# A change to a kernel

A Trainium2 kernel in raw Bass. Each change is traced through the code before it is run; then its result is given, and at the end why.

## The inputs

From the reference program:

~~~python
D_MODEL = 1024
BATCH = 1
SEQ = 512
DEPTH = 2
N_MIXERS = 2
N_REC_LAYERS = (DEPTH + 1) // 2
N_ATT_LAYERS = DEPTH // 2
EPS = 1e-6
D_RNN = D_MODEL
RG_BLOCKS = 4
RG_BW = D_RNN // RG_BLOCKS
CONV_W = 4
RG_C = 8.0
H_ATT = 16
D_QK = 64
D_V = 64
D_LAT = 128
H_IDX = 8
D_IDX = 64
TOPK_MAX = 256
Q_BLOCK = 128
ATT_SCALE = D_QK ** -0.5
IDX_W_SCALE = (H_IDX ** -0.5) * (D_IDX ** -0.5)
ATT_IN_SPLITS = [H_ATT * D_QK,
                 H_ATT * D_QK + D_LAT,
                 H_ATT * D_QK + D_LAT + H_IDX * D_IDX,
                 H_ATT * D_QK + D_LAT + H_IDX * D_IDX + D_IDX]
ATT_IN_DIM = ATT_IN_SPLITS[-1] + H_IDX
NUM_BUCKETS = 32
MAX_DISTANCE = 128
MAX_EXACT = NUM_BUCKETS // 2
D_FF = 4 * D_MODEL
DEPTH_2 = 1
GLA_HEADS = 4
GLA_KEY_DIM = D_MODEL // 2
GLA_VALUE_DIM = D_MODEL
GLA_HEAD_K = GLA_KEY_DIM // GLA_HEADS
GLA_HEAD_V = GLA_VALUE_DIM // GLA_HEADS
GATE_RANK = 16
GATE_NORMALIZER = 16.0
CHUNK = 64
POOL_GROUPS = 4
POOL_WIDTH = D_MODEL // 2
def setup_inputs(seed=0):
    out = dict(first_inputs(seed))
    for name, value in second_inputs(seed + 1).items():
        if name != "x":
            out[name + "_2"] = value
    return out
def setup_inputs(seed=0):
    import zlib
    import numpy as np
    out = dict(_drawn_inputs(seed))
    spreads = {}
    factors = {'rec_b_a': 8.0,
     'rec_b_x': 8.0,
     'att_kv_norm_g': 8.0,
     'rel_bias': 2.812,
     'b_decay_fwd_2': 4.916,
     'b_decay_bwd_2': 4.915,
     'gla_norm_2': 3.555,
     'pool_scale_2': 2.723,
     'norm_ffn_2': 2.672}
    for name, (base, spread) in spreads.items():
        noise = np.random.default_rng([zlib.crc32(name.encode()), seed]).standard_normal(out[name].shape)
        drawn = base * np.exp(spread * noise) if base else spread * noise
        out[name] = __import__('jax').numpy.asarray(drawn.astype(out[name].dtype))
    for name, factor in factors.items():
        out[name] = (out[name] * factor).astype(out[name].dtype)
    return out
~~~

## The kernel

This version passes the check below. Parts that the changes do not touch are left out, as marked.

~~~python
import concourse.bass as bass
from concourse import mybir
from contextlib import ExitStack
import numpy as np
F = mybir.dt.float32
R = mybir.dt.float32r
BF = mybir.dt.bfloat16
U32 = mybir.dt.uint32
ALU = mybir.AluOpType
ACT = mybir.ActivationFunctionType
KB = 1024
S = 512
# ... lines 13 to 16 left out
    def add(self, *labels):
        for label in labels:
            assert label not in self.slot, label
            self.slot[label] = len(self.slot)
# ... lines 21 to 23 left out
    def bank(self, label):
        return self.banks[self.place(label)[0]]
# ... lines 26 to 28 left out
    def full(self, label):
        b, k = self.place(label)
        return self.filled[b], k + 1
    def free(self, label):
        b, k = self.place(label)
        return self.emptied[b], k + 1
    def put(self, label):
        return self.filled[self.place(label)[0]], 1
    def take(self, label):
        return self.emptied[self.place(label)[0]], 1
class Steps:
    def __init__(self, sem):
        self.sem, self.n = sem, 0
    def inc(self):
        self.n += 1
        return self.sem, 1
    def now(self):
        return self.sem, self.n
# ... lines 47 to 57 left out
def program(nc, I, out, scratch):
    ctx = ExitStack()
    def sem(name):
        return ctx.enter_context(nc.semaphore(name))
# ... lines 62 to 73 left out
    X = at("X", o_x, [128, 8, S])
    Ahi = at("Ahi", o_ahi, [128, 8, S], R)
    Alo = at("Alo", o_alo, [128, 8, S], R)
    stage = [at("stage", o_stage + i * 8 * KB, [128, 8, 256]) for i in range(2)]
    whi = [at("whi", o_whi + i * 8 * KB, [128, 8, 256], R) for i in range(2)]
    wlo = [at("wlo", o_wlo + i * 8 * KB, [128, 8, 256], R) for i in range(2)]
# ... lines 80 to 90 left out
    def pool(name, kb, shape, dt=F):
        return at(name, o_pool + kb * KB, shape, dt)
    def f32(ap):
        return ap.bitcast(F)
    ident = const("ident", [128, 128])
    identb = const("identb", [128, 128], BF)
    ones = const("ones", [128, 128])
    onesc = const("onesc", [128, 1])
    epsc = const("epsc", [128, 1])
    cols = const("cols", [128, 153])
    maskf = const("maskf", [128, 128])
    maskb = const("maskb", [128, 128])
    half = const("half", [128, 16])
# ... lines 104 to 111 left out
    ring = Ring(banks[:6], [sem(f"s_full{i}") for i in range(6)], [sem(f"s_free{i}") for i in range(6)])
# ... lines 113 to 126 left out
    units, u_of, u_end, on_pool = [], {}, {}, set()
# ... lines 128 to 130 left out
        u_of[label] = len(units)
# ... lines 132 to 137 left out
    ain, wo = I["att_w_in"][0, :, :], I["att_w_o"][0, :, :]
# ... lines 139 to 166 left out
    for label, n0 in ((("Q", 0), Q0), (("K", 0), K0), (("V", 0), V0), (("V", 1), V0 + 256), (("Q", 1), Q0 + 256), (("R", 0), R0),
                      (("K", 1), K0 + 256), (("R", 1), R0 + 256), (("GA", 0), GA0), (("V", 2), V0 + 512), (("R", 2), R0 + 512),
                      (("GA", 1), GA0 + 256), (("V", 3), V0 + 768), (("R", 3), R0 + 768), (("GA", 2), GA0 + 512), (("GA", 3), GA0 + 768)):
# ... lines 170 to 175 left out
    for g in range(3):
        if g < 2:
            plan_ffn(g + 1)
# ... lines 179 to 185 stand in the diff
        loaded[u % 2] += 16 * len(pieces)
        t_load.append(loaded[u % 2])
# ... lines 188 to 198 left out
    def ring_mlp(l):
        blocks(("up", l, 0), 8, [("root", l)])
        for g in range(4):
# ... lines 202 to 208 stand in the diff
        ring.add(*[("ga", n, g, j) for g in range(2) for j in range(2)])
        u_end["ga", n // 2 * 2] = ("ga", n, 1, 1)
    blocks(("gate",), 8)
# ... lines 212 to 219 left out
    for m in range(8):
# ... lines 221 to 223 left out
        u_end["q", m // 2] = ("q", m)
# ... lines 225 to 237 stand in the diff
    ring_mlp(1)
# ... lines 239 to 286 left out
    blocks(("fd", 2), 6)
# ... lines 288 to 305 stand in the diff
    s_mix, s_yh, s_yl = sem("s_mix"), sem("s_yh"), sem("s_yl")
# ... lines 307 to 309 left out
    s_kkd, s_csq, s_c = (sem(n) for n in ("s_kkd", "s_csq", "s_c"))
# ... lines 311 to 317 stand in the diff
    s_std, s_var, s_x2, s_sz = sem("s_std"), sem("s_var"), sem("s_x2"), sem("s_sz")
# ... lines 319 to 323 left out
    s_ft, s_fgate, s_fu = sem("s_ft"), sem("s_fgate"), sem("s_fu")
# ... lines 325 to 331 stand in the diff
    XC = pool("XC", 0, [128, 8, S])
# ... lines 333 to 335 left out
    TR = pool("TR", 64, [128, 8, S])
    U = pool("U", 32, [128, 8, S])
    YSh, YSl = pool("YSh", 16, [128, 8, S], R), pool("YSl", 32, [128, 8, S], R)
    tmp = [pool("tmp", 80 + 2 * i, [128, S]) for i in range(6)]
# ... lines 340 to 353 left out
    pT = [pool("pT", 98 + 2 * i, [128, 4, 128]) for i in range(4)]
# ... lines 355 to 363 left out
    stat = pool("stat", 93.75, [128, 8, 4])
# ... lines 365 to 397 left out
    tiles = [(j, h) for j in range(4) for h in range(16)]
# ... lines 399 to 413 left out
    def scored(dot):
        j, h = dot
# ... lines 416 to 421 stand in the diff
        j = tiles[i][0]
        return (pt[i % 8] if j else pt0[i % 8])[:, 0:(j + 1) * 128]
    def x_there(k):
        return s_xin[k if k < 2 else k // 2 + 1], 16
    def whole(u):
        return max(k.stop for k, _, _ in units[u]), max(n.stop for _, n, _ in units[u])
    def sync_program(e):
# ... lines 429 to 449 left out
        load_x(4, 6, 2)
# ... lines 451 to 456 stand in the diff
        for j in range(4):
# ... lines 458 to 463 left out
    def gpsimd_program(e):
        def lo(u):
            s = u % 2
            nk, n = whole(u)
            e.wait_ge(s_hi, u + 1)
            e.tensor_tensor(lo_of(u)[:, 0:nk, 0:n], stage[s][:, 0:nk, 0:n], f32(hi_of(u)[:, 0:nk, 0:n]), ALU.subtract).then_inc(s_lo[s], 1)
        def square(fill, m, ready):
            n = SQ[fill] + m
            e.wait_ge(*ready)
            if m == 0:
                e.tensor_tensor(sqa[:, :], X[:, m, :], X[:, m, :], ALU.mult).then_inc(s_sq, 1)
            else:
                e.wait_ge(s_sq, n)
                e.tensor_tensor(sqt[:, :], X[:, m, :], X[:, m, :], ALU.mult).then_inc(s_pstep, 1)
                pstep[0] += 1
                e.wait_ge(s_pstep, pstep[0])
                e.tensor_tensor(sqa[:, :], sqa[:, :], sqt[:, :], ALU.add).then_inc(s_sq, 1)
# ... lines 481 to 483 left out
        e.memset(ones[:, :], 1.0).then_inc(s_const, 1)
        e.memset(onesc[:, :], 1.0).then_inc(s_const, 1)
        e.memset(epsc[:, :], 1e-6).then_inc(s_const, 1)
        e.wait_ge(s_const, CONST["ident0"])
        e.affine_select(out=ident[:, :], in_=ident[:, :], compare_op=ALU.not_equal, fill=1.0, base=0,
                        pattern=[[-1, 128]], channel_multiplier=1).then_inc(s_const, 1)
# ... lines 490 to 501 stand in the diff
            return e.affine_select(out=view, in_=view, compare_op=op, fill=0.0, base=first,
                                   pattern=[[step, view.shape[1]]], channel_multiplier=mult)
        e.wait_ge(s_const, CONST["maskf0"])
        keep(maskf[:, :], ALU.is_ge, -1, 1, 0).then_inc(s_const, 1)
        e.wait_ge(s_const, CONST["maskf1"])
        keep(maskf[:, 64:128], ALU.is_ge, 1, 0, -64).then_inc(s_const, 1)
# ... lines 508 to 576 left out
        lo(53)
# ... lines 578 to 583 stand in the diff
        e.wait_ge(s_osl, 8)
        for m in range(8):
            square("mlp1", m, ring.free(("wo", m)))
# ... lines 587 to 639 left out
    def tensor_program(e):
        def begin(label):
            sem_, n = ring.before(label)
            if n:
                e.wait_ge(sem_, n)
            return ring.bank(label)
        def take_unit(label):
            u = u_of[label]
            e.wait_ge(s_lo[u % 2], u // 2 + 1)
            return u
        def three(ps, hi, lo, rh, rl, first, last):
            e.matmul(ps, hi, rh, start=first, stop=False)
            e.matmul(ps, hi, rl, start=False, stop=False)
            return e.matmul(ps, lo, rh, start=False, stop=last)
        def product(label, s, c0_, hi, lo, nk=8, k0=0, ka=0, width=128, ready=None, n0=0):
            ps = begin(label)
            for k in range(nk):
                if ready is not None:
                    e.wait_ge(ready, n0 + ka + k + 1)
                i = three(ps[0:width, :], hi_of(s)[:, k0 + k, c0_:c0_ + width], lo_of(s)[:, k0 + k, c0_:c0_ + width],
                          hi[:, ka + k, :], lo[:, ka + k, :], k == 0, k == nk - 1)
            i.then_inc(*ring.put(label))
        def gemm(name, n, hi, lo, ready, n0, nk=8, hook=None, first=0):
            for m in range(first, first + n):
                if m % 2 == 0:
                    s = take_unit((*name, m // 2))
                product((*name, m), s, m % 2 * 128, hi, lo, nk=nk, ready=ready if m == first else None, n0=n0)
                if m == 1 and hook:
                    hook()
        def transposes(label, parts, ident_=ident):
# ... lines 670 to 673 left out
        def root(label, fill):
            ps = begin(label)
            e.wait_ge(s_sq, SQ[fill] + 8)
            e.matmul(ps[:, :], ones[:, :], sqa[:, :], start=True, stop=True).then_inc(*ring.put(label))
        e.wait_ge(s_const, CONST["ident"])
        def turn_identity(n):
# ... lines 680 to 685 stand in the diff
                e.wait_ge(s_lo_a, k // 2 + 1)
            else:
                take_unit(("xr", 0))
            e.wait_ge(s_alo, k + 1)
            for m in range(2):
                i = three(first[m][:, :], whi[0][:, k, m * 128:(m + 1) * 128], wlo[0][:, k, m * 128:(m + 1) * 128], Ahi[:, k, :], Alo[:, k, :], k == 0, k == 7)
                if k == 7:
# ... lines 693 to 701 stand in the diff
            for g in range(2):
                for j in range(2):
# ... lines 704 to 710 stand in the diff
                ps = ring.bank(("ro", m)) if half else begin(("ro", m))
                for k in range(4 * half, 4 * half + 4):
                    if m == 0:
                        e.wait_ge(s_yl, k + 1)
                    i = three(ps[:, :], hi_of(s)[:, k, m % 2 * 128:m % 2 * 128 + 128], lo_of(s)[:, k, m % 2 * 128:m % 2 * 128 + 128],
# ... lines 716 to 722 stand in the diff
                if g < 3:
                    gemm(("up", l, g + 1), 8, Ahi, Alo, None, 0)
                gemm(("dn", l, g), 8, Hhi[g % 2], Hlo[g % 2], s_hlo, 32 * l + 8 * g)
# ... lines 726 to 733 left out
        ps = begin("wit")
# ... lines 735 to 738 left out
        ps = begin("cn")
        e.wait_ge(s_csq, 1)
        e.matmul(ps[:, :], ones[:, :], cvar[:, :], start=True, stop=True).then_inc(*ring.put("cn"))
        def dots_of(group):
            for label in group:
                _, j, h = label
# ... lines 745 to 772 left out
        for c in range(8):
            ps = begin(("K", c))
            e.matmul(ps[:, :], ukT[:, c, :], cT[:, :], start=True, stop=True).then_inc(*ring.put(("K", c)))
        def values_of(j, i):
            ps = begin(("val", j, i))
            if j == 0 and i == 0:
# ... lines 779 to 790 stand in the diff
                if j == 0:
# ... lines 792 to 802 stand in the diff
            g, c = t // 4, t % 4
            if t % 4 == 0 and g >= 2:
                e.wait_ge(s_osl, g - 1)
# ... lines 806 to 809 left out
# ... lines 810 to 816 stand in the diff
            if m % 2 == 0 and half == 0:
                take_unit(("wo", m // 2))
            s = u_of["wo", m // 2]
            ps = ring.bank(("wo", m)) if half else begin(("wo", m))
            for k in range(4 * half, 4 * half + 4):
                i = three(ps[:, :], hi_of(s)[:, k, m % 2 * 128:m % 2 * 128 + 128], lo_of(s)[:, k, m % 2 * 128:m % 2 * 128 + 128],
# ... lines 823 to 847 stand in the diff
        gemm(("wo",), 4, OSh, OSl, None, 0, first=4)
        mlp(1)
        s = take_unit("lr")
# ... lines 851 to 853 left out
        ps = begin("ss")
        e.wait_ge(s_tsp, 14)
        e.matmul(ps[:, :], ones[:, :], sqa[:, :], start=True, stop=True).then_inc(*ring.put("ss"))
        ps = begin("ss2")
# ... lines 858 to 862 left out
        ps = begin("rt")
# ... lines 864 to 991 left out
        def last_product(m, half):
            label, s, cols = ("fd", 2, m), u_of["fd", 2, 3], slice(256 * half, 256 * half + 256)
# ... lines 994 to 1035 left out
        for j in (2, 3):
            turn_y(7, j).then_inc(*ring.put(("y", 1, j)))
    def scalar_program(e):
        st = Steps(s_act)
        def hi(u):
# ... lines 1041 to 1047 stand in the diff
            e.activation(Ahi[:, m, :], X[:, m, :], ACT.Identity, scale=gc).then_inc(s_ahi, 1)
        def std_of(label, n):
            e.wait_ge(*ring.full(label))
            e.activation(std[:, :], ring.bank(label)[:, :], ACT.Sqrt, bias=epsc[:, 0:1], scale=1.0 / n).then_inc(*ring.take(label))
# ... lines 1052 to 1070 left out
        first_weights(3, s_w[0], s_hi)
# ... lines 1072 to 1082 stand in the diff
        e.activation(spl[:, 16:24], c1("lam", 0, 8), ACT.Abs).then_inc(s_spl, 1)
        e.wait_ge(s_spl, 1)
# ... lines 1085 to 1110 stand in the diff
            e.wait_ge(*ring.free(("ga", c // 2, 0, c % 2)))
            if c > 1:
                e.wait_ge(s_w1, c - 1)
            e.activation(tmp[2 + c % 2][:, :], TR[:, c, :], ACT.Tanh, bias=spl[:, 8 + c:9 + c], scale=spl[:, 8 + c:9 + c]).then_inc(s_dec, 1)
            e.wait_ge(s_dec, 2 * c + 1)
            e.activation(TR[:, c, :], TR[:, c, :], ACT.Exp, bias=spl[:, c:c + 1], scale=spl[:, c:c + 1]).then_inc(s_dec, 1)
        def gelu(m):
            e.wait_ge(*ring.free(("gate", m)))
            e.activation(G[:, m, :], G[:, m, :], ACT.Gelu_apprx_tanh).then_inc(s_gelu, 1)
        def y_high(c):
# ... lines 1121 to 1137 stand in the diff
        gelu(0)
        gelu(1)
        gelu(2)
        hi(9)
        for step, c in ((y_high, 0), (gelu, 3), (y_high, 1), (gelu, 4), (y_high, 2)):
            step(c)
        hi(10)
# ... lines 1145 to 1154 stand in the diff
                if m == 4:
                    e.wait_ge(*ring.full(("ro", 5)))
# ... lines 1157 to 1193 left out
        def weighted(group):
            for label in group:
                _, j, h = label
# ... lines 1197 to 1231 left out
        def exponent(i):
            j, h = tiles[i]
            p = p_of(i)
            e.wait_ge(*ring.free(("s", i)))
            e.activation(p, p, ACT.Exp, bias=stat[:, i % 8, 0:1], scale=-1.0, accum_out=stat[:, i % 8, 1:2]).then_inc(s_exp, 1)
# ... lines 1237 to 1263 stand in the diff
            if what == "e":
                e.wait_ge(*ring.free(("wo", m)))
# ... lines 1266 to 1360 left out
        for h in range(4):
# ... lines 1362 to 1371 left out
                gate_tanh(h - 1)
# ... lines 1373 to 1387 stand in the diff
                copy_v(h + 1)
# ... lines 1389 to 1391 left out
        for what, m in product_order(8):
# ... lines 1393 to 1409 left out
        for what, m in product_order(4):
# ... lines 1411 to 1414 left out
        for what, m in product_order(8):
# ... lines 1416 to 1455 left out
        def scaled_y(n, m, half):
            cols = slice(256 * half, 256 * half + 256)
# ... lines 1458 to 1474 left out
    def vector_program(e):
        st = Steps(s_dve)
        def lo(u):
            if u in on_pool:
                return
            s = u % 2
            nk, n = whole(u)
            e.wait_ge(s_hi, u + 1)
            e.tensor_tensor(lo_of(u)[:, 0:nk, 0:n], stage[s][:, 0:nk, 0:n], f32(hi_of(u)[:, 0:nk, 0:n]), ALU.subtract).then_inc(s_lo[s], 1)
# ... lines 1484 to 1492 left out
        def root(label, fill):
            e.wait_ge(*ring.free(label))
            e.reciprocal(rstd[:, :], std[:, :]).then_inc(s_rstd, 1)
            e.wait_ge(s_rstd, RSTD[fill])
# ... lines 1497 to 1516 left out
        e.wait_ge(s_hi_b, 1)
# ... lines 1518 to 1528 stand in the diff
        def shifted(m):
# ... lines 1530 to 1533 left out
        for m in range(8):
# ... lines 1535 to 1550 left out
            e.wait_ge(*ring.free(("xr", m)))
            e.wait_ge(s_tap, m + 1)
            for k in range(1, 4):
                i = e.scalar_tensor_tensor(x, p[:, k:k + S], c1("convw", 8 * k + m), x, ALU.mult, ALU.add)
# ... lines 1555 to 1562 stand in the diff
            for c in blocks_:
                e.wait_ge(*ring.free(("ga", c // 2, 1, c % 2)))
                e.scalar_tensor_tensor(XC[:, c, :], tmp[c % 2][:, :], 1.0, XC[:, c, :], ALU.add, ALU.mult).then_inc(s_v, 1)
        def bound(*blocks_):
            for c in blocks_:
                e.wait_ge(s_dec, 2 * c + 2)
                e.tensor_tensor(tmp[4][:, :], TR[:, c, :], TR[:, c, :], ALU.mult).then_inc(s_a2, 1)
                e.wait_ge(s_a2, c + 1)
                e.scalar_tensor_tensor(U[:, c, :], tmp[4][:, :], 1.0, tmp[2 + c % 2][:, :], ALU.add, ALU.mult).then_inc(s_w1, 1)
                e.wait_ge(s_w1, c + 1)
# ... lines 1573 to 1584 left out
        def y_low(*blocks_):
            for c in blocks_:
                e.wait_ge(s_yh, c + 1)
                e.tensor_tensor(YSl[:, c, :], XC[:, c, :], f32(YSh[:, c, :]), ALU.subtract).then_inc(s_yl, 1)
# ... lines 1589 to 1607 stand in the diff
        mix(0)
# ... lines 1609 to 1629 left out
        lo(11)
# ... lines 1631 to 1641 stand in the diff
                e.wait_ge(*ring.free(("ro", m)))
                scaled_lo("mlp0", m, c1("mlp0", m))
# ... lines 1644 to 1702 left out
        def rounds():
            for j in (1, 2, 3):
# ... lines 1705 to 1707 left out
                for i in range(16):
# ... lines 1709 to 1714 stand in the diff
        search = rounds()
        for m in range(8):
            scale_out(QT[:, m, :], ("q", m))
# ... lines 1718 to 1724 stand in the diff
            nk = (j + 1) * 128
            p, s4, label = p_of(i), stat[:, i % 8, :], ("s", i)
# ... lines 1727 to 1733 left out
            e.tensor_tensor_reduce(out=p, in0=ring.bank(label)[:, 0:nk], in1=GB[:, h, 127 + 128 * j::-1], scale=-1.0, scalar=3.0e38,
                                   op0=ALU.add, op1=ALU.min, accum_out=s4[:, 0:1]).then_inc(*ring.take(label))
        def over_sum(i):
            e.wait_ge(s_exp, i + 1)
# ... lines 1738 to 1745 stand in the diff
            e.wait_ge(s_osh, g + 1)
            e.tensor_tensor(OSl[:, c0_:c0_ + 4, rows], banks[6 + g % 2][:, :].rearrange("p (c q) -> p c q", c=4), f32(OSh[:, c0_:c0_ + 4, rows]),
                            ALU.subtract).then_inc(s_osl, 1)
        def copy_values(j):
# ... lines 1750 to 1776 stand in the diff
                lo(u_of["wo", m] + 1)
            if what == "e":
                add_x(("wo", m), m)
                e.wait_ge(*ring.free(("wo", m)))
# ... lines 1781 to 1895 left out
        for h in range(4):
# ... lines 1897 to 1920 left out
# ... lines 1921 to 1929 stand in the diff
# ... lines 1930 to 1936 left out
        for what, m in product_order(8):
# ... lines 1938 to 1947 left out
        for what, m in product_order(4):
# ... lines 1949 to 1984 left out
        for what, m in product_order(4):
# ... lines 1986 to 1990 left out
        for what, m in product_order(8):
# ... lines 1992 to 2029 left out
        def last_x(n, m, half):
            cols = slice(256 * half, 256 * half + 256)
# ... lines 2032 to 2060 left out
_INS = ["rec_w_in", "rec_w_a", "rec_w_x", "rec_w_out", "att_w_in", "att_w_uk", "att_w_uv", "att_w_o", "rel_bias", "mlp_w_up", "mlp_w_down",
        "w_in_2", "w_decay_up_fwd_2", "w_decay_up_bwd_2", "w_branch_gla_2", "w_pool_group_2", "w_out_2", "w_ffn_in_2", "w_ffn_out_2"]
def tables():
# ... lines 2064 to 2067 left out
    onehot = (np.arange(32)[:, None] == bucket[None, :]).astype(np.float32)
# ... lines 2069 to 2074 left out
def kernel(**inputs):
# ... lines 2076 to 2080 left out
    arrays, args = {}, {}
# ... lines 2082 to 2088 stand in the diff
    out = nc.dram_tensor("out", (1, 512, 1024), _mybir.dt.float32, kind="ExternalOutput").ap()
# ... lines 2090 to 2093 left out
~~~

## The check

Each version is built for the chip and then run in the instruction-level simulator with its race detector on. The run must end, and the outputs must be finite and agree with the reference within bounds. A version can fail by a data race, a semaphore race, a deadlock, NaN or inf, wrong values, a read of memory that it has not written, or a refusal by the build. The simulator fills memory that was never written with NaN and refuses most reads of bytes that still belong to an earlier tile.

## Change 1, to the kernel above

~~~diff
--- before.py
+++ after.py
@@ -179,7 +179,7 @@
         panels(("fd", g), fout, 0, 1024, *FG[g])
     s_w = [sem("s_load0"), sem("s_load1")]
     s_load_a, s_load_b = [sem(f"s_load_a{i}") for i in range(3)], sem("s_load_b")
-    s_hi_a, s_lo_a, s_hi_b, s_lo_b = (sem(n) for n in ("s_hi_a", "s_lo_a", "s_hi_b", "s_lo_b"))
+    s_hi_a, s_lo_a, s_hi_b, s_lo_b, s_hi_c, s_lo_c = (sem(n) for n in ("s_hi_a", "s_lo_a", "s_hi_b", "s_lo_b", "s_hi_c", "s_lo_c"))
     s_hi, s_lo = sem("s_hi"), [sem("s_lo0"), sem("s_lo1")]
     loaded, t_load = [0, 0], []
     for u, pieces in enumerate(units):
@@ -202,7 +202,7 @@
             if g < 3:
                 blocks(("up", l, g + 1), 8)
             blocks(("dn", l, g), 8)
-    ring.add(("xr", 0), ("xr", 1), ("xr", 2), "root_x", *[("xr", m) for m in range(3, 8)])
+    ring.add(("xr", 0), ("xr", 1), ("xr", 2), ("xr", 3), "root_x", *[("xr", m) for m in range(4, 8)])
     for m in range(4):
         u_end["xr", m] = ("xr", 2 * m + 1)
     for n in range(4):
@@ -225,13 +225,16 @@
         if m == 3:
             ring.add(("uk", 0), ("uk", 1))
     ring.add(*[("K", c) for c in range(8)])
-    for t in range(34):
-        if t < 32:
-            ring.add(("s", 2 * t), ("s", 2 * t + 1))
+    for t in range(24):
+        ring.add(("s", 2 * t), ("s", 2 * t + 1))
         if t < 8:
             ring.add(("val", t // 2, t % 2))
         if t >= 2:
-            ring.add(("t", 2 * t - 4), *([("wo", 0)] if t == 33 else []), ("t", 2 * t - 3))
+            ring.add(("t", 2 * t - 4), ("t", 2 * t - 3))
+    for t in range(24, 32, 2):
+        ring.add(*[("s", 2 * t + x) for x in range(4)])
+        ring.add(*[("t", 2 * t - 4 + x) for x in range(4)])
+    ring.add(("t", 60), ("t", 61), ("t", 62), ("wo", 0), ("t", 63))
     ring.add(*[("wo", m) for m in range(1, 8)])
     for m in range(4):
         u_end["wo", m] = ("wo", 2 * m + 1)
@@ -288,18 +291,18 @@
     ring.add(*[("y", 0, j) for j in range(4)], ("fd", 2, 6), ("fd", 2, 7), *[("y", 1, j) for j in range(4)])
     u_end["fd", 2, 3] = ("fd", 2, 7)
     ends = [u_end[label] for label, u in sorted(u_of.items(), key=lambda x: x[1])]
-    s_cols, s_xin, s_x4 = sem("s_cols"), [sem(f"s_xin{b}") for b in range(5)], sem("s_x4")
+    s_cols, s_xin, s_xtok = sem("s_cols"), [sem(f"s_xin{b}") for b in range(5)], [sem(f"s_xtok{b}") for b in range(4)]
     s_const = sem("s_const")
     CONST = {name: i + 1 for i, name in enumerate(["ident0", "identb0", "ones", "onesc", "eps", "ident", "identb",
                                                    "maskf0", "maskb0", "maskf1", "masks", "maskb1", "maskb2"])}
     s_ahi, s_alo = sem("s_ahi"), sem("s_alo")
-    FILL = {"rec": 0, "mlp0": 8, "att": 16, "mlp1": 24, "gla": 32, "ffn": 40}
+    FILL = {"mlp0": 8, "att": 16, "mlp1": 24, "gla": 32, "ffn": 40}
     s_sq = sem("s_sq")
-    SQ = {"rec": 0, "mlp0": 8, "att": 16, "mlp1": 24, "ffn": 32, "out": 40}
+    SQ = {"mlp0": 0, "att": 8, "mlp1": 16, "ffn": 24, "out": 32}
     s_rstd = sem("s_rstd")
-    RSTD = {"rec": 1, "mlp0": 2, "att": 3, "mlp1": 4, "gla": 5, "ffn": 6}
+    RSTD = {"mlp0": 1, "att": 2, "mlp1": 3, "gla": 4, "ffn": 5}
     s_dve, s_act = sem("s_dve_steps"), sem("s_act_steps")
-    s_vec = sem("s_vec")
+    s_ssq, s_ssd, s_diag, s_vec = sem("s_ssq"), sem("s_ssd"), sem("s_diag"), sem("s_vec")
     s_xc, s_xch, s_xcl, s_spl, s_spl2 = sem("s_xc"), sem("s_xch"), sem("s_xcl"), sem("s_spl"), sem("s_spl2")
     s_v, s_dec, s_a2, s_w1, s_r, s_ux, s_scan = (sem(n) for n in ("s_v", "s_dec", "s_a2", "s_w1", "s_r", "s_ux", "s_scan"))
     s_gelu, s_tap = sem("s_gelu"), sem("s_tap")
@@ -311,7 +314,7 @@
     s_pen, s_found = [sem(f"s_pen{j}") for j in range(4)], sem("s_found")
     s_sco = [sem(f"s_sco{j}") for j in range(4)]
     s_rel, s_relp, s_relw = sem("s_rel"), sem("s_relp"), sem("s_relw")
-    s_exp, s_rec, s_p, s_pv = (sem(n) for n in ("s_exp", "s_rec", "s_p", "s_pv"))
+    s_exp, s_rec, s_p, s_pd, s_pv = (sem(n) for n in ("s_exp", "s_rec", "s_p", "s_pd", "s_pv"))
     s_osh, s_osl = sem("s_osh"), sem("s_osl")
     s_tsa, s_tsp = sem("s_tsa"), sem("s_tsp")
     s_wd, s_wp, s_ic, s_cm = sem("s_wd"), sem("s_wp"), sem("s_ic"), sem("s_cm")
@@ -325,7 +328,11 @@
     s_y, s_rtok, s_yt, s_fh, s_xh = sem("s_y"), sem("s_rtok"), sem("s_yt"), sem("s_fh"), sem("s_xh")
     s_sqh, s_rts, s_last = sem("s_sqh"), sem("s_rts"), sem("s_last")
     s_out = [sem(f"s_out{j}") for j in range(4)]
-    x4 = pool("x4", 48, [128, 4, S])
+    xtok = pool("xtok", 0, [128, 4, 1024])
+    xsq = pool("xsq", 16, [128, 1024])
+    diag = pool("diag", 20, [128, 4, 128])
+    ssq = pool("ssq", 22, [128, 8])
+    xsd = pool("xsd", 24, [128, 1024])
     NT = 94
     sqt, sqa, std, rstd = (pool(n, NT + 2 * i, [128, S]) for i, n in enumerate(("sqt", "sqa", "std", "rstd")))
     gt = [pool("gt", 102 + 2 * i, [128, S]) for i in range(2)]
@@ -416,6 +423,15 @@
         if h == 0:
             return s_relw, {1: 1, 2: 2, 3: 3, 0: 11}[j]
         return (s_rel, 7 * (j - 1) + h) if j in (1, 2) else (s_relp, 7 * (3 - j) // 3 + h)
+    def pT_of(i):
+        j, b = tiles[i][0], i % 8
+        return pT[b // 2][:, 2 * (b % 2):2 * (b % 2) + j + 1, :] if j < 2 else pT[i % 4][:, 0:j + 1, :]
+    def pT_read(i):
+        return i - 7 if i < 32 else 2 * i - 38 if i < 36 else i - 3
+    def gathers(t):
+        return [t - 4] if t < 19 else [15, 16] if t == 19 else [t - 3]
+    def scaled_by_dve(i):
+        return tiles[i][0] == 3 and i % 4 == 3
     def by_dve(i):
         return tiles[i][0] == 3 and i % 2 == 1
     def p_of(i):
@@ -451,6 +467,9 @@
         load_first(3, s_w[0])
         e.dma_start(stage[1][:, :, 0:128], units[1][0][2][:, :, 0:128]).then_inc(s_load_b, 16)
         e.dma_start(stage[1][:, :, 128:256], units[1][0][2][:, :, 128:256]).then_inc(s_w[1], 16)
+        xtin = I["x"].rearrange("o (b p) n -> p (o b) n", p=128)
+        for b in range(4):
+            e.dma_start(xtok[:, b, :], xtin[:, b, :]).then_inc(s_xtok[b], 16)
         for u in range(2, len(units)):
             load(u)
         oview = out.rearrange("o (b p) n -> p (o b) n", p=128)
@@ -490,12 +509,6 @@
         e.wait_ge(s_const, CONST["identb0"])
         e.affine_select(out=identb[:, :], in_=identb[:, :], compare_op=ALU.not_equal, fill=1.0, base=0,
                         pattern=[[-1, 128]], channel_multiplier=1).then_inc(s_const, 1)
-        for m in range(4):
-            square("rec", m, x_there(m))
-        for m in range(4, 8):
-            e.wait_ge(s_x4, m - 3)
-            e.wait_ge(s_sq, SQ["rec"] + m)
-            e.tensor_tensor(sqa[:, :], sqa[:, :], x4[:, m - 4, :], ALU.add).then_inc(s_sq, 1)
         e.memset(maskf[:, :], 1.0).then_inc(s_const, 1)
         e.memset(maskb[:, :], 1.0).then_inc(s_const, 1)
         def keep(view, op, mult, step, first):
@@ -578,6 +591,8 @@
         lo(54)
         penalty(2)
         for i, (j, h) in enumerate(tiles):
+            if scaled_by_dve(i):
+                continue
             e.wait_ge(s_rec, i + 1)
             p = p_of(i)
             e.tensor_scalar(p, p, stat[:, i % 8, 2:3], None, ALU.mult).then_inc(s_p, 1)
@@ -680,6 +695,12 @@
             for i in range(n):
                 e.transpose(banks[7][:, i % 4 * 128:(i % 4 + 1) * 128], ident[:, :], ident[:, :])
         turn_identity(24)
+        def first_root():
+            ps = begin("root_x")
+            e.wait_ge(s_diag, 4)
+            for j in range(4):
+                t = e.matmul(ps[:, j * 128:(j + 1) * 128], ones[:, :], diag[:, j, :], start=True, stop=True)
+            t.then_inc(*ring.put("root_x"))
         first = [begin(("xr", m)) for m in range(2)]
         for k in range(8):
             if k < 6:
@@ -693,9 +714,16 @@
                     i.then_inc(*ring.put(("xr", m)))
         e.wait_ge(s_lo_b, 1)
         product(("xr", 2), u_of["xr", 1], 0, Ahi, Alo)
-        root("root_x", "rec")
-        product(("xr", 3), take_unit(("xr", 1)), 128, Ahi, Alo)
-        gemm(("xr",), 4, Ahi, Alo, None, 0, first=4)
+        s, ps = take_unit(("xr", 1)), begin(("xr", 3))
+        for k in range(8):
+            if k == 4:
+                first_root()
+            i = three(ps[:, :], whi[1][:, k, 128:256], wlo[1][:, k, 128:256], Ahi[:, k, :], Alo[:, k, :], k == 0, k == 7)
+        i.then_inc(*ring.put(("xr", 3)))
+        e.wait_ge(s_lo_c, 1)
+        product(("xr", 4), u_of["xr", 2], 0, Ahi, Alo)
+        product(("xr", 5), take_unit(("xr", 2)), 128, Ahi, Alo)
+        gemm(("xr",), 2, Ahi, Alo, None, 0, first=6)
         for n in range(4):
             if n % 2 == 0:
                 s = take_unit(("ga", n))
@@ -704,7 +732,7 @@
                     product(("ga", n, g, j), s, j * 128, XCh, XCl, nk=2, k0=(n % 2) * 4 + g * 2, ka=2 * n, ready=s_xcl if g == 0 and j == 0 else None)
         gemm(("gate",), 8, Ahi, Alo, None, 0)
         for half in range(2):
-            for m in range(4):
+            for m in range(6):
                 if half == 0 and m % 2 == 0:
                     s = take_unit(("ro", m // 2))
                 s = u_of["ro", m // 2]
@@ -716,7 +744,7 @@
                               YSh[:, k, :], YSl[:, k, :], k == 0, k == 7)
                 if half:
                     i.then_inc(*ring.put(("ro", m)))
-        gemm(("ro",), 4, YSh, YSl, None, 0, first=4)
+        gemm(("ro",), 2, YSh, YSl, None, 0, first=6)
         def mlp(l):
             gemm(("up", l, 0), 8, Ahi, Alo, s_alo, FILL[f"mlp{l}"], hook=lambda: root(("root", l), f"mlp{l}"))
             for g in range(4):
@@ -779,12 +807,12 @@
                 e.wait_ge(s_uv, 16)
             e.matmul(ps[:, :], cT[:, j * 128:(j + 1) * 128], w_uv[:, 8 * i:8 * i + 8, :].rearrange("p h v -> p (h v)"),
                      start=True, stop=True).then_inc(*ring.put(("val", j, i)))
-        def logits(t):
+        def logits(t, n=2):
             j = tiles[2 * t][0]
             nk = (j + 1) * 128
             if t % 8 == 0:
                 e.wait_ge(s_pen[j], 1)
-            for i in (2 * t, 2 * t + 1):
+            for i in range(2 * t, 2 * t + n):
                 h = tiles[i][1]
                 p0 = (h % 2) * 64
                 ps = begin(("s", i))
@@ -792,11 +820,14 @@
                     e.wait_ge(*ring.free(("K", h // 2)))
                     e.wait_ge(*ring.free(("q", h // 2)))
                 e.matmul(ps[:, 0:nk], QT[p0:p0 + 64, h // 2, j * 128:(j + 1) * 128], KT[p0:p0 + 64, h // 2, 0:nk], start=True, stop=False)
-            for i in (2 * t, 2 * t + 1):
+            for i in range(2 * t, 2 * t + n):
                 e.matmul(ring.bank(("s", i))[:, 0:nk], identb[:, :], pen[:, wk_off[j]:wk_off[j] + nk], start=False, stop=True).then_inc(*ring.put(("s", i)))
         def turn_p(i):
             j, h = tiles[i]
-            e.wait_ge(s_p, i + 1)
+            if scaled_by_dve(i):
+                e.wait_ge(s_pd, (i - 48) // 4 + 1)
+            else:
+                e.wait_ge(s_p, i + 1 - max(i - 47, 0) // 4)
             transposes(("t", i), [p_of(i)[:, k * 128:(k + 1) * 128] for k in range(j + 1)])
         def gather(t):
             j, h = tiles[2 * t]
@@ -810,7 +841,7 @@
             for k in range(j + 1):
                 for x in range(2):
                     i = e.matmul(banks[6 + g % 2][64 * x:64 * x + 64, c * 128:(c + 1) * 128], VT[:, k, (h + x) * 64:(h + x + 1) * 64],
-                                 pT[(2 * t + x) % 4][:, k, :], start=(k == 0), stop=(k == j))
+                                 pT_of(2 * t + x)[:, k, :], start=(k == 0), stop=(k == j))
                     if k == j:
                         i.then_inc(s_pv, 1)
         def out_half(m, half):
@@ -823,25 +854,34 @@
                           OSh[:, k, :], OSl[:, k, :], k == 0, k == 7)
             if half:
                 i.then_inc(*ring.put(("wo", m)))
-        for t in range(32 + 3):
-            if t < 32:
-                logits(t)
+        for t in range(24):
+            logits(t)
             if t < 8:
                 values_of(t // 2, t % 2)
-            if 2 <= t < 34:
+            if t >= 2:
                 turn_p(2 * t - 4)
-                if t == 33:
-                    gather(30)
-                    e.wait_ge(s_osl, 7)
-                    out_half(0, 0)
                 turn_p(2 * t - 3)
-            if t == 34:
-                out_half(1, 0)
-                gather(31)
-                out_half(2, 0)
-                out_half(3, 0)
-            elif 3 <= t < 33:
-                gather(t - 3)
+            if t >= 4:
+                for pair_ in gathers(t):
+                    gather(pair_)
+        for t in range(24, 32, 2):
+            logits(t, 4)
+            for i in range(2 * t - 4, 2 * t):
+                turn_p(i)
+            gather(t - 3)
+            gather(t - 2)
+        turn_p(60)
+        turn_p(61)
+        gather(29)
+        turn_p(62)
+        gather(30)
+        e.wait_ge(s_osl, 7)
+        out_half(0, 0)
+        turn_p(63)
+        out_half(1, 0)
+        gather(31)
+        out_half(2, 0)
+        out_half(3, 0)
         e.wait_ge(s_osl, 8)
         for m in range(4):
             out_half(m, 1)
@@ -1041,7 +1081,9 @@
             s = u % 2
             nk, n = whole(u)
             e.wait_ge(s_w[s], t_load[u])
-            if u >= 2:
+            if u == u_of["ro", 2]:
+                e.wait_ge(*ring.full(("gate", 7)))
+            elif u >= 2:
                 e.wait_ge(*ring.full(ends[u - 2]))
             e.activation(hi_of(u)[:, 0:nk, 0:n], stage[s][:, 0:nk, 0:n], ACT.Copy).then_inc(s_hi, 1)
         def scaled_hi(m, gc):
@@ -1072,11 +1114,20 @@
         first_hi(7)
         e.wait_ge(s_load_b, 16)
         e.activation(whi[1][:, :, 0:128], stage[1][:, :, 0:128], ACT.Copy).then_inc(s_hi_b, 1)
-        for m in range(4, 8):
-            e.activation(x4[:, m - 4, :], X[:, m, :], ACT.Square).then_inc(s_x4, 1)
         e.wait_ge(s_w[1], 16)
         e.activation(whi[1][:, :, 128:256], stage[1][:, :, 128:256], ACT.Copy).then_inc(s_hi, 1)
-        hi(2)
+        for j in (2, 3):
+            if j == 3:
+                e.wait_ge(s_ssq, 1)
+            e.wait_ge(s_xtok[j], 16)
+            e.activation(xsq[:, :], xtok[:, j, :], ACT.Square, accum_out=ssq[:, j:j + 1]).then_inc(s_ssq, 1)
+        e.wait_ge(s_ssq, 2)
+        e.wait_ge(s_ssd, 2)
+        e.activation(ssq[:, 4:8], ssq[:, 0:4], ACT.Sqrt, bias=epsc[:, 0:1], scale=1.0 / 1024).then_inc(s_ssq, 1)
+        e.wait_ge(s_w[0], t_load[2])
+        e.wait_ge(*ring.full(ends[0]))
+        e.activation(whi[0][:, :, 0:128], stage[0][:, :, 0:128], ACT.Copy).then_inc(s_hi_c, 1)
+        e.activation(whi[0][:, :, 128:256], stage[0][:, :, 128:256], ACT.Copy).then_inc(s_hi, 1)
         def first_tap(m):
             e.wait_ge(*ring.free(("xr", m)))
             e.activation(XC[:, m, :], pads[m % 3][:, 0:S], ACT.Identity, scale=c1("convw", m), bias=c1("convb", m)).then_inc(s_tap, 1)
@@ -1085,26 +1136,27 @@
         e.activation(spl[:, 16:24], spl[:, 16:24], ACT.Exp, scale=-1.0).then_inc(s_spl, 1)
         e.wait_ge(s_spl, 2)
         e.activation(spl[:, 16:24], spl[:, 16:24], ACT.Ln, bias=onesc[:, 0:1]).then_inc(s_spl, 1)
+        def gate_half(n, g):
+            for j in range(2):
+                c, label = 2 * n + j, ("ga", n, g, j)
+                e.wait_ge(*ring.full(label))
+                if g == 0:
+                    e.activation(TR[:, c, :], ring.bank(label)[:, :], ACT.Tanh, bias=half[:, c:c + 1], scale=0.5).then_inc(*ring.take(label))
+                else:
+                    if c > 1:
+                        e.wait_ge(s_v, c - 1)
+                    e.activation(tmp[c % 2][:, :], ring.bank(label)[:, :], ACT.Tanh, bias=half[:, 8 + c:9 + c], scale=0.5).then_inc(*ring.take(label))
         def gates(n):
-            for g in range(2):
-                for j in range(2):
-                    c, label = 2 * n + j, ("ga", n, g, j)
-                    e.wait_ge(*ring.full(label))
-                    if g == 0:
-                        e.activation(TR[:, c, :], ring.bank(label)[:, :], ACT.Tanh, bias=half[:, c:c + 1], scale=0.5).then_inc(*ring.take(label))
-                    else:
-                        if c > 1:
-                            e.wait_ge(s_v, c - 1)
-                        e.activation(tmp[c % 2][:, :], ring.bank(label)[:, :], ACT.Tanh, bias=half[:, 8 + c:9 + c], scale=0.5).then_inc(*ring.take(label))
-        std_of("root_x", 1024)
+            gate_half(n, 0)
+            gate_half(n, 1)
         first_tap(0)
         for m in range(8):
             if m < 7:
                 first_tap(m + 1)
-            if m in (2, 4, 6):
-                hi(m // 2 + 2)
-            if m == 7:
-                gates(0)
+            if m % 2 == 1:
+                hi(m // 2 + 3)
+            if m in (5, 6):
+                gate_half(0, m - 5)
             e.wait_ge(s_xc, m + 1)
             e.activation(XCh[:, m, :], XC[:, m, :], ACT.Copy).then_inc(s_xch, 1)
         def decay(c):
@@ -1121,17 +1173,18 @@
             e.wait_ge(s_mix, c + 1)
             e.activation(YSh[:, c, :], XC[:, c, :], ACT.Copy).then_inc(s_yh, 1)
         gates(1)
-        hi(6)
         e.wait_ge(s_spl2, 2)
         decay(0)
         decay(1)
         gates(2)
+        hi(7)
         decay(2)
         gates(3)
-        hi(7)
-        for c in range(3, 8):
+        for c in range(3, 6):
             decay(c)
         hi(8)
+        decay(6)
+        decay(7)
         for c in range(8):
             e.wait_ge(s_w1, c + 1)
             e.activation(U[:, c, :], U[:, c, :], ACT.Sqrt, scale=0.25).then_inc(s_r, 1)
@@ -1145,10 +1198,12 @@
         for step, c in ((y_high, 3), (gelu, 5), (y_high, 4), (gelu, 6), (y_high, 5)):
             step(c)
         hi(11)
-        for step, c in ((gelu, 7), (y_high, 6), (y_high, 7)):
-            step(c)
+        gelu(7)
+        hi(12)
+        y_high(6)
+        y_high(7)
         for what, m in product_order(8):
-            if what == "w" and m:
+            if what == "w" and m > 1:
                 hi(u_of["ro", m] + 1)
             if what == "e":
                 e.wait_ge(*ring.free(("ro", m)))
@@ -1237,27 +1292,37 @@
         def copy_pT(i):
             j, h = tiles[i]
             e.wait_ge(*ring.full(("t", i)))
-            if i > 3:
-                e.wait_ge(s_pv, i - 3)
-            e.activation(pT[i % 4][:, 0:j + 1, :].rearrange("p a c -> p (a c)"), ring.bank(("t", i))[:, 0:(j + 1) * 128], ACT.Copy).then_inc(*ring.take(("t", i)))
+            if i > 7:
+                e.wait_ge(s_pv, pT_read(i))
+            e.activation(pT_of(i).rearrange("p a c -> p (a c)"), ring.bank(("t", i))[:, 0:(j + 1) * 128], ACT.Copy).then_inc(*ring.take(("t", i)))
         def copy_out_hi(g):
             j, c0_ = g // 2, g % 2 * 4
             e.wait_ge(s_pv, 8 * g + 8)
             e.activation(OSh[:, c0_:c0_ + 4, j * 128:(j + 1) * 128], banks[6 + g % 2][:, :].rearrange("p (c q) -> p c q", c=4), ACT.Copy).then_inc(s_osh, 1)
-        for t in range(32 + 3):
+        for t in range(24):
             if t == 0:
                 copy_values(0)
-            if t < 32:
-                exponent(2 * t)
-                exponent(2 * t + 1)
+            exponent(2 * t)
+            exponent(2 * t + 1)
             if t < 8 and t % 2 == 0 and t:
                 copy_values(t // 2)
-            if 2 <= t < 34:
+            if t >= 2:
                 copy_pT(2 * t - 4)
-                if not by_dve(2 * t - 3):
-                    copy_pT(2 * t - 3)
-            if t >= 3 and (t - 3) % 4 == 3:
+                copy_pT(2 * t - 3)
+            if t in (7, 11, 15, 19, 22):
+                copy_out_hi(t // 4 - 1)
+        for t in range(24, 32, 2):
+            for x in (0, 1):
+                exponent(2 * t + 2 * x)
+                exponent(2 * t + 2 * x + 1)
+                for i in (2 * t - 4 + 2 * x, 2 * t - 3 + 2 * x):
+                    if not by_dve(i):
+                        copy_pT(i)
+            if t in (26, 30):
                 copy_out_hi((t - 3) // 4)
+        for t in (32, 33):
+            copy_pT(2 * t - 4)
+        copy_out_hi(7)
         for what, m in product_order(8):
             if what == "w" and m:
                 hi(u_of["wo", m] + 1)
@@ -1373,15 +1438,15 @@
             if h < 3:
                 decays(h + 1)
                 decay_factors(h + 1)
+            if h == 0:
+                hi(u_of["K", 1] + 1)
             out_squares(h)
             if h < 3:
                 remaining(h + 1)
             out_root(h)
-            if h == 0:
-                hi(u_of["K", 1] + 1)
-            elif h < 3:
+            if 0 < h < 3:
                 hi(u_of["V", h + 1] + 1)
-            else:
+            elif h == 3:
                 hi(u_of["GA", 3] + 1)
             out_scaled(h)
             if 0 < h < 3:
@@ -1518,11 +1583,28 @@
         e.tensor_tensor(wlo[1][:, :, 0:128], stage[1][:, :, 0:128], f32(whi[1][:, :, 0:128]), ALU.subtract).then_inc(s_lo_b, 1)
         e.wait_ge(s_hi, 2)
         e.tensor_tensor(wlo[1][:, :, 128:256], stage[1][:, :, 128:256], f32(whi[1][:, :, 128:256]), ALU.subtract).then_inc(s_lo[1], 1)
+        for j in (0, 1):
+            if j == 1:
+                e.wait_ge(s_ssd, 1)
+            e.wait_ge(s_xtok[j], 16)
+            e.tensor_tensor_reduce(out=xsd[:, :], in0=xtok[:, j, :], in1=xtok[:, j, :], scale=1.0, scalar=0.0, op0=ALU.mult, op1=ALU.add,
+                                   accum_out=ssq[:, j:j + 1]).then_inc(s_ssd, 1)
         for i in range(3):
             e.memset(pads[i][:, 0:3], 0.0).then_inc(*st.inc())
         e.tensor_scalar(half[:, 0:16], c1("b_a", 0, 16), 0.5, None, ALU.mult).then_inc(s_vec, 1)
-        lo(2)
-        root("root_x", "rec")
+        e.wait_ge(s_ssq, 3)
+        e.reciprocal(ssq[:, 0:4], ssq[:, 4:8]).then_inc(*st.inc())
+        e.wait_ge(*st.now())
+        e.wait_ge(s_const, CONST["ident"])
+        for j in range(4):
+            e.tensor_scalar(diag[:, j, :], ident[:, :], ssq[:, j:j + 1], None, ALU.mult).then_inc(s_diag, 1)
+        e.wait_ge(s_hi_c, 1)
+        e.tensor_tensor(wlo[0][:, :, 0:128], stage[0][:, :, 0:128], f32(whi[0][:, :, 0:128]), ALU.subtract).then_inc(s_lo_c, 1)
+        e.wait_ge(*ring.full("root_x"))
+        e.tensor_copy(rstd[:, :], ring.bank("root_x")[:, :]).then_inc(*ring.take("root_x"))
+        e.wait_ge(s_hi, 3)
+        e.tensor_tensor(wlo[0][:, :, 128:256], stage[0][:, :, 128:256], f32(whi[0][:, :, 128:256]), ALU.subtract).then_inc(s_lo[0], 1)
+        e.wait_ge(*ring.free("root_x"))
         def xc_low(m):
             e.wait_ge(s_xch, m + 1)
             e.tensor_tensor(XCl[:, m, :], XC[:, m, :], f32(XCh[:, m, :]), ALU.subtract).then_inc(s_xcl, 1)
@@ -1555,8 +1637,8 @@
                 i.then_inc(*(st.inc() if k < 3 else (s_xc, 1)))
                 if k < 3:
                     e.wait_ge(*st.now())
-            if m in (2, 4, 6):
-                lo(m // 2 + 2)
+            if m % 2 == 1:
+                lo(m // 2 + 3)
         e.wait_ge(s_xc, 8)
         xc_low(7)
         def driven(*blocks_):
@@ -1589,19 +1671,19 @@
         def gate_out(m):
             scale_out(G[:, m, :], ("gate", m))
         driven(0, 1, 2, 3)
-        lo(6)
         bound(0, 1)
         driven(4, 5)
+        lo(7)
         bound(2)
         driven(6, 7)
-        lo(7)
         e.wait_ge(*ring.full(("ga", 3, 1, 1)))
         bound(3)
         gate_out(0)
-        bound(4, 5, 6)
+        bound(4)
+        lo(8)
+        bound(5, 6)
         gate_out(1)
         bound(7)
-        lo(8)
         scan(0, 1)
         gate_out(2)
         scan(2)
@@ -1631,11 +1713,12 @@
         mix(6)
         y_low(5)
         gate_out(7)
+        lo(12)
         mix(7)
         y_low(6)
         y_low(7)
         for what, m in product_order(8):
-            if what == "w" and m:
+            if what == "w" and m > 1:
                 lo(u_of["ro", m] + 1)
             if what == "e":
                 add_x(("ro", m), m)
@@ -1709,6 +1792,7 @@
                     if i or j > 1:
                         e.wait_ge(s_found, 16 * (j - 1) + i)
                     e.max(t8[:, 0, :], wsl).then_inc(*st.inc())
+                    yield
                     e.wait_ge(*st.now())
                     e.match_replace(wsl, t8[:, 0, :], wsl, -3.4e38).then_inc(s_found, 1)
                     yield
@@ -1718,7 +1802,7 @@
             for h in range(4):
                 if m < 2 and (m or h):
                     score(2, 4 * m + h)
-            for _ in range((4, 4, 7, 8, 4, 4, 4, 3)[m]):
+            for _ in range(2 * (4, 4, 7, 8, 4, 4, 4, 3)[m]):
                 next(search)
         def soften(i):
             j, h = tiles[i]
@@ -1738,8 +1822,8 @@
             e.reciprocal(stat[:, i % 8, 2:3], stat[:, i % 8, 1:2]).then_inc(s_rec, 1)
         def copy_pT(i):
             e.wait_ge(*ring.full(("t", i)))
-            e.wait_ge(s_pv, i - 3)
-            e.tensor_copy(pT[i % 4][:, :, :].rearrange("p a c -> p (a c)"), ring.bank(("t", i))[:, :]).then_inc(*ring.take(("t", i)))
+            e.wait_ge(s_pv, pT_read(i))
+            e.tensor_copy(pT_of(i).rearrange("p a c -> p (a c)"), ring.bank(("t", i))[:, :]).then_inc(*ring.take(("t", i)))
         def out_lo(g):
             j, c0_ = g // 2, g % 2 * 4
             rows = slice(j * 128, (j + 1) * 128)
@@ -1750,27 +1834,38 @@
             label = ("val", j, 1)
             e.wait_ge(*ring.full(label))
             e.tensor_copy(VT[:, j, 512:1024], ring.bank(label)[:, :]).then_inc(*ring.take(label))
-        for t in range(32 + 3):
-            if t < 32:
-                soften(2 * t)
-                if t:
-                    over_sum(2 * t - 1)
-                soften(2 * t + 1)
-                over_sum(2 * t)
-            if t == 32:
-                over_sum(63)
-            if 2 <= t < 34 and by_dve(2 * t - 3):
-                copy_pT(2 * t - 3)
+        def scale_p(i):
+            e.wait_ge(s_rec, i + 1)
+            e.tensor_scalar(p_of(i), p_of(i), stat[:, i % 8, 2:3], None, ALU.mult).then_inc(s_pd, 1)
+        for t in range(24):
+            soften(2 * t)
+            if t:
+                over_sum(2 * t - 1)
+            if 2 <= t <= 21:
+                next(search)
+            soften(2 * t + 1)
+            over_sum(2 * t)
             if t < 8 and t % 2 == 1:
                 copy_values(t // 2)
-            if t in (2, 5, 8, 10, 12, 14, 16, 17, 18, 19):
-                next(search)
-            if t == 20:
+            if t in (8, 12, 16, 20, 23):
+                out_lo((t + 1) // 4 - 2)
+            if t == 22:
                 wsl = work[:, wk_off[3]:wk_off[3] + S]
                 e.wait_ge(s_found, 48)
                 e.tensor_scalar(pen[:, wk_off[3]:wk_off[3] + S], wsl, -3.2e38, -1e30, ALU.is_gt, ALU.mult).then_inc(s_pen[3], 1)
-            if t >= 7 and (t - 7) % 4 == 0:
-                out_lo((t - 7) // 4)
+        for t in range(24, 32, 2):
+            for x in range(4):
+                soften(2 * t + x)
+                if x or t == 24:
+                    over_sum(2 * t + x - 1)
+                if by_dve(2 * t - 4 + x):
+                    copy_pT(2 * t - 4 + x)
+            over_sum(2 * t + 3)
+            scale_p(2 * t + 3)
+            if t in (26, 30):
+                out_lo((t - 6) // 4)
+        copy_pT(61)
+        copy_pT(63)
         out_lo(7)
         for what, m in product_order(8):
             if what == "w":
@@ -1921,9 +2016,10 @@
             if h < 3:
                 decays(h + 1)
                 queries(h + 1)
+            if h == 0:
+                lo(u_of["K", 1] + 1)
             out_over_root(h)
             if h == 0:
-                lo(u_of["K", 1] + 1)
                 scale_out(QK[:, 5, :], ("qk", 5))
                 scale_out(QK[:, 7, :], ("qk", 7))
             elif h < 3:
@@ -2082,7 +2178,7 @@
     onehot, inv = tables()
     laid = {"onehot": onehot, "invcount": inv, "xT": _np.ascontiguousarray(inputs["x"][0].T),
             "cols": _np.ascontiguousarray(_np.concatenate([_np.asarray(inputs[name]).reshape(-1, 128) for name in _COLS]).T)}
-    for name in _INS + ["xT", "cols", "onehot", "invcount"]:
+    for name in _INS + ["x", "xT", "cols", "onehot", "invcount"]:
         a = laid[name] if name in laid else _np.ascontiguousarray(inputs[name])
         arrays[f"in_{name}"] = a
         args[name] = nc.dram_tensor(f"in_{name}", a.shape, _mybir.dt.from_np(a.dtype), kind="ExternalInput").ap()
~~~

### Trace

1. Hunks in order.
- Semaphores `s_hi_c`, `s_lo_c` are added.
- Ring order: `("xr",3)` goes before `root_x`; the s/t/val/wo order of attention is rewritten.
- `s_x4` goes, `s_xtok[4]` comes; FILL, SQ and RSTD lose "rec"; `s_ssq`, `s_ssd`, `s_diag`, `s_pd` are added.
- `x4` goes; `xtok`, `xsq`, `diag`, `ssq`, `xsd` come in at pool 0, 16, 20, 22 and 24 KB.
- Helpers `pT_of`, `pT_read`, `gathers`, `scaled_by_dve`.
- Sync: four token-major loads of x. Pool: "rec" squares removed, some p scalings skipped.
- PE: `first_root`, xr 3..5 reshaped, six `ro` halves, new attention order.
- ACT: `hi` wait for `ro 2`, squares and Sqrt of `ssq`, a split unit 2, gates earlier, new hi order, attention loops.
- DVE: matching halves; `search` yields twice per round. GLA: one `hi`/`lo` pair earlier. Host: `x` becomes an input.

2. Do the "rec" counters shift together? `SQ["mlp0"]` is 0 and Pool issues no earlier square; the `root_x` path no longer uses s_sq. RSTD drops by one, matching the removed `root("root_x","rec")`. FILL keeps its numbers because s_ahi and s_alo still count the first eight. Closed.

3. New buffers. xtok is 4*1024*4 = 16 KB at 0..16, the bytes of XC. XC is first written by `first_tap(0)`, after `ring.free(("xr",0))`. The printed DVE stream issues `ssq` work and the `rstd` copy before `shifted`, whose body is left out, and that work waits `s_ssq` 3, after ACT's own reads. xsq 16..20, diag 20..22, ssq at 22 and xsd 24..28 do not overlap each other. xsq and xsd are reused after `s_ssq` 1 and `s_ssd` 1.

4. The statistic. DVE fills ssq columns 0 and 1, ACT fills 2 and 3. ACT then waits `s_ssq` 2 and `s_ssd` 2 and runs `e.activation(ssq[:, 4:8], ssq[:, 0:4], ACT.Sqrt, bias=epsc[:, 0:1], ...)`. DVE waits `s_ssq` 3, takes the reciprocal, waits its own step, waits `CONST["ident"]`, and writes four diagonals. `ones` transposed times `diag[:, j, :]` puts token j*128+c's scale in every row. Values are right.

5. But who orders `epsc` for that Sqrt? Pool writes it: `e.memset(epsc[:, :], 1e-6).then_inc(s_const, 1)`, the fifth s_const increment. ACT's printed waits before the Sqrt are `s_load_b`, `s_w[1]`, `s_xtok[2]`, `s_xtok[3]`, `s_ssq`, and `s_ssd`. The first four are DMA completions, `s_ssq` is ACT itself, and `s_ssd` comes from DVE.

6. Does DVE carry the Pool order? Before its squares DVE waits `s_hi_b` and `s_hi` 2, both from ACT, and `s_xtok`. Its `e.wait_ge(s_const, CONST["ident"])` comes later, after `e.wait_ge(s_ssq, 3)`, hence after the Sqrt. No Pool increment reaches ACT by this route.

7. How was it ordered before? `hi(2)` waited `ring.full(ends[0])`, a PE increment, and PE had waited `s_const` up to "ident" (6), which includes eps. `std_of("root_x")` came after that. Now `e.wait_ge(*ring.full(ends[0]))` stands after the Sqrt. The removed block also took the path Pool `s_sq` to PE to `root_x` full. The Trainium skill's overview page says that engines run in parallel and synchronize only through semaphores, so an early memset is no order. Lines 1052-1070 of the ACT program and the DVE preamble are left out; an s_const wait there would close this, and none is printed.

8. xr order in PE. xr0..3 take banks 0..3, root_x 4, xr4 5, xr5 reuses xr0's. `first_root` is issued between k=3 and k=4 of xr3 into another bank. Its four starts hit disjoint columns of one bank, and the Trainium skill's PSUM page says such a start clears bits, not data; each product is complete on its own. xr4 waits `s_lo_c`, whose source waited `s_hi_c`, after xr1 is full. No cycle.

9. Could `hi(12)` overwrite unit 10 in whi[0]? `hi_of` is left out. The passing loop holds `if m == 4: e.wait_ge(*ring.full(("ro", 5)))`, just where scaled writes into Ahi[4..7] begin; that fits unit 12 living in Ahi/Alo, 8 KB of it. Then the new wait on `("gate",7)` is the one that frees them. Six ro banks equal the ring's six, and unit 13 still waits ro 3. No fault is shown.

10. hi order: 3, 4, 5, 6 at m=1, 3, 5, 7, then 7 to 12. hi(6) waits ga(1,1,1); its bank is ga(0,0,1)'s, freed by `gate_half(0,0)` at m=5, and it needs XCh only to k=3. It proceeds.

11. Attention counters. Skipped tiles are 51, 55, 59, 63: turn_p(52) waits s_p 52 (53-1), turn_p(56) 55, and turn_p(51) s_pd 1. All match.

12. pT slots. i=8 waits s_pv 1 (slot of 0). i=32 covers halves of 24 and 25 and waits 26; i=35 waits 32; i=36 waits 33. At t=19 `gathers` gives 15 and 16, so copy 35 proceeds after gather 15. Pairs cover 0..31 once: 20 at t=23, 21 and 22 at t=24, 27 and 28 at t=30, then 29, 30, 31.

13. Output groups. gather(16) needs s_osl 3: out_lo(2) at DVE t=16, after ACT t=15. gather(24) at t=26 needs 5: out_lo(4) at t=23. gather(28) needs 6: out_lo(5) at t=26. Ring at the tail: t62 reuses t56, wo0 t57, t63 t58, all copied by then. No cycle.

14. `search`: 48 rounds with two yields make 96; calls are 2*38 + 20 = 96, ending at t=21, and the s_found 48 wait at t=22 holds. `st.now()` after a yield only covers more of DVE's own completed issues. The GLA move rests on left-out ring order; nothing printed shows a loop.

15. Weighing. Counters, slots and rings agree wherever printed. The one unordered pair is Pool's memset of `epsc` against ACT's Sqrt, moved ahead of the PE wait that used to cover it. It does not need bad timing to be a race for a detector that follows semaphores, though left-out ACT lines could hold the missing wait. The forecast is a data race on `epsc`, with a pass as the alternative.

Verdict before the run: it fails with a data race (chance of passing: 45 in 100).

### Result

The version passed the check. It also gave the right result on a Trainium2 chip.

## Why change 1 passed

A near version deadlocked:

~~~text
DeadlockException: Deadlock detected!
simulate(): machine quiescent with 38 timeline(s) still parked — deadlock:
  core 0 I-11107: parked on SemWait { wait: SyncWait { sync_type: semaphore, id: 100, ant_name: Some("s_full0"), wait_mode: sem_ge_imm, wait_value: Some(5), wait_reg: None }, receive_overhead_ns: 8 }
  core 0 I-13018: parked on SemWait { wait: SyncWait { sync_type: semaphore, id: 124, ant_name: Some("s_hi"), wait_mode: sem_ge_imm, wait_value: Some(8), wait_reg: None }, receive_overhead_ns: 7 }
[cut]
~~~

From that version to this one:

~~~diff
--- before.py
+++ after.py
@@ -1176,7 +1176,7 @@
         e.wait_ge(s_spl2, 2)
         decay(0)
-        hi(7)
         decay(1)
         gates(2)
+        hi(7)
         decay(2)
         gates(3)
@@ -1672,8 +1672,7 @@
             scale_out(G[:, m, :], ("gate", m))
         driven(0, 1, 2, 3)
-        bound(0)
+        bound(0, 1)
+        driven(4, 5)
         lo(7)
-        bound(1)
-        driven(4, 5)
         bound(2)
         driven(6, 7)
~~~

The place that could most easily break is where ACT converts unit 7. `hi(7)` waits `ring.full(ends[5])`. By the order of the products, unit 5 ends with `("ga", 3, 1, 1)`. Counting from `ring.add`, nine labels (eight xr and `root_x`) precede the ga labels, so this one is slot 9 + 15 = 24: bank 0, full count 5. Slot 18, `("ga", 2, 0, 1)`, holds bank 0 before it, and only `gates(2)` empties that, on ACT.

The rule comes from the code: an engine that waits for a product to be full must already have issued any take of its own that frees the bank of that product or of one that PE fills before it. Here `gates(2)` stands before `hi(7)`, and besides its own four products `gates(2)` waits only for s_v 3 and 4, which `driven(0, 1, 2, 3)` gives; those products' banks (slots 11 to 14) were emptied before it.

The near version had `hi(7)` between `decay(0)` and `decay(1)`, ahead of `gates(2)`. ACT then waits for PE to fill slot 24. PE fills in order and stops one product earlier, at slot 23, `("ga", 3, 1, 0)`, until ACT empties slot 17, `("ga", 2, 0, 0)`; slot 18 comes next, and `gates(2)` empties both. The message fits: I-11107 is parked on `s_full0` at 5, likely ACT's `hi(7)`. I-13018, on `s_hi` at 8, is likely `lo(7)` with `e.wait_ge(s_hi, u + 1)`, a victim. The modulo in `place` is not printed, but bank 0 and value 5 agree with it.

The trace in hindsight. Step 10 is where the risk was passed over. It worked out `hi(6)` properly, then wrote "then 7 to 12" and did not test `hi(7)`, which the change moves up from behind `gates(3)` to just behind `gates(2)`, the earliest of those places that works. The same count, slot 24 against slot 18, was open in the printed ring order and would have closed it.

Steps 5 to 7 correctly find no printed s_const wait ahead of the moved Sqrt on `epsc`, but step 15 turns that into a predicted race, although it allows that left-out ACT lines could hold the missing wait. The run with the race detector reported none, though the passing version still has that Sqrt ahead of `e.wait_ge(*ring.full(ends[0]))`. Which line orders it is not shown by the printed code, so the printed lines could not establish the race. The recounts in steps 11 to 14 hold: s_p 52, s_pv 32 for tile 35, s_osl 3 and 96 yields.

To carry over. When a weight conversion that waits for a product is moved along an engine that also empties the ring's banks, find the product's slot and the slot six before it, and check that the engine's own take of that earlier slot comes first.
